# Rebalancing the cross-attention residual norm, the tail of the expert-value accumulation, and the schedule of the prompt expert picks

A Trainium2 kernel in raw Bass, reviewed for correctness before it was run.

## The reference

~~~python
import jax
import jax.numpy as jnp
from jax import lax
import numpy as np
D_MODEL = 2048
BATCH = 1
SEQ = 256
DEPTH = 1
DEC_BATCH = 1
DEC_SEQ = 32
PAST_LEN = 128
CHUNK = 64
D_CONV = 1024
CONV_WIDTH = 31
N_HEADS = 16
N_KV_HEADS = 4
HEAD_DIM = 64
GROUP = N_HEADS // N_KV_HEADS
D_ATTN = N_HEADS * HEAD_DIM
KV_DIM = N_KV_HEADS * HEAD_DIM
D_MIX = D_CONV + D_ATTN
IN_COLS = 2 * D_CONV + D_ATTN + 2 * KV_DIM
ROT_DIM = HEAD_DIM // 4
ROPE_THETA = 500000.0
WINDOW = 128
WINDOW_CHUNKS = WINDOW // CHUNK
N_MEM = 256
MEM_HEADS = 4
MEM_HEAD_DIM = 128
D_MEM = MEM_HEADS * MEM_HEAD_DIM
PEER_HEADS = 8
N_KEYS = 128
N_EXPERTS = N_KEYS * N_KEYS
PEER_DK = 256
PEER_TOPK = 16
PEER_BLOCK = 256
EPS = 1e-6
NEG = -1e30
kernel_name = "hymba_conformer_swa_peer_stream_step"
def rmsnorm(x, g):
    xf = x.astype(jnp.float32)
    y = xf * lax.rsqrt(jnp.mean(xf * xf, axis=-1, keepdims=True) + EPS)
    return (y * g.astype(jnp.float32)).astype(x.dtype)
def layernorm(x, g, b):
    xf = x.astype(jnp.float32)
    mu = jnp.mean(xf, axis=-1, keepdims=True)
    var = jnp.mean(jnp.square(xf - mu), axis=-1, keepdims=True)
    y = (xf - mu) * lax.rsqrt(var + EPS) * g.astype(jnp.float32) + b.astype(jnp.float32)
    return y.astype(x.dtype)
def partial_rope(x, pos):
    half = ROT_DIM // 2
    inv_freq = jnp.power(jnp.float32(ROPE_THETA), -(2.0 * jnp.arange(half, dtype=jnp.float32)) / ROT_DIM)
    ang = pos.astype(jnp.float32)[:, None] * inv_freq[None, :]
    cos = jnp.cos(ang)[None, :, None, :]
    sin = jnp.sin(ang)[None, :, None, :]
    xr = x[..., :ROT_DIM].astype(jnp.float32)
    x1, x2 = xr[..., :half], xr[..., half:]
    rot = jnp.concatenate([x1 * cos - x2 * sin, x2 * cos + x1 * sin], axis=-1).astype(x.dtype)
    return jnp.concatenate([rot, x[..., ROT_DIM:]], axis=-1)
def sink_gqa_attention(q, k, v, sinks, mask):
    lead = q.shape[:-3]
    tq, hd = q.shape[-3], q.shape[-1]
    qg = q.reshape(lead + (tq, N_KV_HEADS, GROUP, hd))
    s = jnp.einsum('...qkgd,...skd->...kgqs', qg, k).astype(jnp.float32) * (hd ** -0.5)
    if mask is not None:
        s = jnp.where(mask, s, NEG)
    sink = jnp.broadcast_to(sinks.astype(jnp.float32).reshape(N_KV_HEADS, GROUP, 1, 1), s.shape[:-1] + (1,))
    p = jax.nn.softmax(jnp.concatenate([s, sink], axis=-1), axis=-1)[..., :-1]
    o = jnp.einsum('...kgqs,...skd->...qkgd', p.astype(v.dtype), v)
    return o.reshape(lead + (tq, N_HEADS, hd))
def swa_prompt(q, k, v, sinks):
    b, t = q.shape[:2]
    nc = t // CHUNK
    qc = q.reshape(b, nc, CHUNK, N_HEADS, HEAD_DIM)
    def band(a):
        ac = a.reshape(b, nc, CHUNK, N_KV_HEADS, HEAD_DIM)
        ap = jnp.pad(ac, ((0, 0), (WINDOW_CHUNKS, 0), (0, 0), (0, 0), (0, 0)))
        return jnp.concatenate([ap[:, j:j + nc] for j in range(WINDOW_CHUNKS + 1)], axis=2)
    kb, vb = band(k), band(v)
    offs = jnp.repeat(jnp.arange(WINDOW_CHUNKS + 1) - WINDOW_CHUNKS, CHUNK)
    key_chunk = jnp.arange(nc)[:, None] + offs[None, :]
    mask = (key_chunk >= 0)[None, :, None, None, None, :]
    o = sink_gqa_attention(qc, kb, vb, sinks, mask)
    return o.reshape(b, t, D_ATTN)
def conformer_conv(a, hist, dw_w, dw_b, ln_g, ln_b):
    glu = a[..., :D_CONV] * jax.nn.sigmoid(a[..., D_CONV:])
    xin = jnp.concatenate([hist.astype(glu.dtype), glu], axis=1)
    y = lax.conv_general_dilated(xin, dw_w[:, None, :].astype(xin.dtype), window_strides=(1,), padding='VALID',
                                 dimension_numbers=('NWC', 'WIO', 'NWC'), feature_group_count=D_CONV)
    y = jax.nn.silu(layernorm(y + dw_b, ln_g, ln_b))
    return y, xin[:, -(CONV_WIDTH - 1):]
def memory_kv(mem, norm_mem_g, w_ck, w_cv):
    b = mem.shape[0]
    mn = rmsnorm(mem, norm_mem_g)
    mk = (mn @ w_ck).reshape(b, -1, MEM_HEADS, MEM_HEAD_DIM)
    mv = (mn @ w_cv).reshape(b, -1, MEM_HEADS, MEM_HEAD_DIM)
    return mk, mv
def cross_attention(xn, mk, mv, w_cq, w_co):
    b, t = xn.shape[:2]
    q = (xn @ w_cq).reshape(b, t, MEM_HEADS, MEM_HEAD_DIM)
    s = jnp.einsum('bqhd,bshd->bhqs', q, mk).astype(jnp.float32) * (MEM_HEAD_DIM ** -0.5)
    p = jax.nn.softmax(s, axis=-1)
    o = jnp.einsum('bhqs,bshd->bqhd', p.astype(mv.dtype), mv).reshape(b, t, D_MEM)
    return o @ w_co
def peer_ffn(xn, w_q, sub_keys, u, v):
    b, t, d = xn.shape
    n = b * t
    xf = xn.reshape(n, d)
    q = (xf @ w_q).reshape(n, PEER_HEADS, 2, PEER_DK // 2)
    s = jnp.einsum('nhpd,hpkd->nhpk', q, sub_keys).astype(jnp.float32)
    sv, si = lax.top_k(s, PEER_TOPK)
    cand = (sv[:, :, 0, :, None] + sv[:, :, 1, None, :]).reshape(n, PEER_HEADS, PEER_TOPK * PEER_TOPK)
    cidx = (si[:, :, 0, :, None] * N_KEYS + si[:, :, 1, None, :]).reshape(n, PEER_HEADS, PEER_TOPK * PEER_TOPK)
    tv, tsel = lax.top_k(cand, PEER_TOPK)
    eidx = jnp.take_along_axis(cidx, tsel, axis=-1).reshape(n, PEER_HEADS * PEER_TOPK)
    g = jax.nn.softmax(tv, axis=-1).reshape(n, PEER_HEADS * PEER_TOPK).astype(xn.dtype)
    nb = -(-n // PEER_BLOCK)
    pad = nb * PEER_BLOCK - n
    xb = jnp.pad(xf, ((0, pad), (0, 0))).reshape(nb, PEER_BLOCK, d)
    ib = jnp.pad(eidx, ((0, pad), (0, 0))).reshape(nb, PEER_BLOCK, PEER_HEADS * PEER_TOPK)
    gb = jnp.pad(g, ((0, pad), (0, 0))).reshape(nb, PEER_BLOCK, PEER_HEADS * PEER_TOPK)
    def expert_block(args):
        xt, it, gt = args
        act = jax.nn.gelu(jnp.einsum('nd,ned->ne', xt, u[it]), approximate=False) * gt
        return jnp.einsum('ne,ned->nd', act, v[it])
    y = lax.map(expert_block, (xb, ib, gb)).reshape(nb * PEER_BLOCK, d)[:n]
    return y.reshape(b, t, d)
def layer_forward(h, pos, conv_hist, swa_k_hist, swa_v_hist, mem_k, mem_v,
                  norm_mix_g, w_in, conv_dw_w, conv_dw_b, conv_ln_g, conv_ln_b, swa_sinks, w_out,
                  norm_cross_g, w_cq, w_co, norm_ffn_g, peer_wq, peer_subkeys, peer_u, peer_v):
    b, t = h.shape[:2]
    xn = rmsnorm(h, norm_mix_g)
    proj = xn @ w_in
    c0 = 2 * D_CONV
    a = proj[..., :c0]
    q = partial_rope(proj[..., c0:c0 + D_ATTN].reshape(b, t, N_HEADS, HEAD_DIM), pos)
    k = partial_rope(proj[..., c0 + D_ATTN:c0 + D_ATTN + KV_DIM].reshape(b, t, N_KV_HEADS, HEAD_DIM), pos)
    v = proj[..., c0 + D_ATTN + KV_DIM:].reshape(b, t, N_KV_HEADS, HEAD_DIM)
    if conv_hist is None:
        conv_hist = jnp.zeros((b, CONV_WIDTH - 1, D_CONV), dtype=a.dtype)
    conv_out, new_conv = conformer_conv(a, conv_hist, conv_dw_w, conv_dw_b, conv_ln_g, conv_ln_b)
    if swa_k_hist is None:
        attn_out = swa_prompt(q, k, v, swa_sinks)
        new_k, new_v = k[:, -WINDOW:], v[:, -WINDOW:]
    else:
        k_all = jnp.concatenate([swa_k_hist.astype(k.dtype), k], axis=1)
        v_all = jnp.concatenate([swa_v_hist.astype(v.dtype), v], axis=1)
        attn_out = sink_gqa_attention(q, k_all, v_all, swa_sinks, None).reshape(b, t, D_ATTN)
        new_k, new_v = k_all[:, -WINDOW:], v_all[:, -WINDOW:]
    h = h + jnp.concatenate([conv_out, attn_out], axis=-1) @ w_out
    h = h + cross_attention(rmsnorm(h, norm_cross_g), mem_k, mem_v, w_cq, w_co)
    h = h + peer_ffn(rmsnorm(h, norm_ffn_g), peer_wq, peer_subkeys, peer_u, peer_v)
    return h, new_conv, new_k, new_v
def setup_inputs(seed: int = 0) -> dict:
    key = jax.random.key(seed)
    ks = jax.random.split(key, 32)
    def nrm(k, shape, scale):
        return jax.random.normal(k, shape, jnp.float32) * scale
    def gain(k, shape):
        return 1.0 + 0.01 * jax.random.normal(k, shape, jnp.float32)
    return {
        "x_prompt": nrm(ks[0], (BATCH, SEQ, D_MODEL), 1.0),
        "x_sample": nrm(ks[1], (DEC_BATCH, DEC_SEQ, D_MODEL), 1.0),
        "mem_prompt": nrm(ks[2], (BATCH, N_MEM, D_MODEL), 1.0),
        "cache_conv": nrm(ks[3], (DEPTH, DEC_BATCH, CONV_WIDTH - 1, D_CONV), 0.5),
        "cache_swa_k": nrm(ks[4], (DEPTH, DEC_BATCH, WINDOW, N_KV_HEADS, HEAD_DIM), 1.0),
        "cache_swa_v": nrm(ks[5], (DEPTH, DEC_BATCH, WINDOW, N_KV_HEADS, HEAD_DIM), 1.0),
        "cache_mem_k": nrm(ks[6], (DEPTH, DEC_BATCH, N_MEM, MEM_HEADS, MEM_HEAD_DIM), 1.0),
        "cache_mem_v": nrm(ks[7], (DEPTH, DEC_BATCH, N_MEM, MEM_HEADS, MEM_HEAD_DIM), 1.0),
        "norm_mix_g": gain(ks[8], (DEPTH, D_MODEL)),
        "w_in": nrm(ks[9], (DEPTH, D_MODEL, IN_COLS), D_MODEL ** -0.5),
        "conv_dw_w": nrm(ks[10], (DEPTH, CONV_WIDTH, D_CONV), CONV_WIDTH ** -0.5),
        "conv_dw_b": nrm(ks[11], (DEPTH, D_CONV), 0.01),
        "conv_ln_g": gain(ks[12], (DEPTH, D_CONV)),
        "conv_ln_b": nrm(ks[13], (DEPTH, D_CONV), 0.01),
        "swa_sinks": nrm(ks[14], (DEPTH, N_HEADS), 0.5),
        "w_out": nrm(ks[15], (DEPTH, D_MIX, D_MODEL), D_MIX ** -0.5),
        "norm_cross_g": gain(ks[16], (DEPTH, D_MODEL)),
        "norm_mem_g": gain(ks[17], (DEPTH, D_MODEL)),
        "w_cq": nrm(ks[18], (DEPTH, D_MODEL, D_MEM), D_MODEL ** -0.5),
        "w_ck": nrm(ks[19], (DEPTH, D_MODEL, D_MEM), D_MODEL ** -0.5),
        "w_cv": nrm(ks[20], (DEPTH, D_MODEL, D_MEM), D_MODEL ** -0.5),
        "w_co": nrm(ks[21], (DEPTH, D_MEM, D_MODEL), D_MEM ** -0.5),
        "norm_ffn_g": gain(ks[22], (DEPTH, D_MODEL)),
        "peer_wq": nrm(ks[23], (DEPTH, D_MODEL, PEER_HEADS * PEER_DK), D_MODEL ** -0.5),
        "peer_subkeys": nrm(ks[24], (DEPTH, PEER_HEADS, 2, N_KEYS, PEER_DK // 2), (PEER_DK // 2) ** -0.5),
        "peer_u": nrm(ks[25], (DEPTH, N_EXPERTS, D_MODEL), D_MODEL ** -0.5),
        "peer_v": nrm(ks[26], (DEPTH, N_EXPERTS, D_MODEL), PEER_HEADS ** -0.5),
        "norm_final_g": gain(ks[27], (D_MODEL,)),
    }
def reference(x_prompt, x_sample, mem_prompt, cache_conv, cache_swa_k, cache_swa_v, cache_mem_k, cache_mem_v,
              norm_mix_g, w_in, conv_dw_w, conv_dw_b, conv_ln_g, conv_ln_b, swa_sinks, w_out,
              norm_cross_g, norm_mem_g, w_cq, w_ck, w_cv, w_co,
              norm_ffn_g, peer_wq, peer_subkeys, peer_u, peer_v, norm_final_g):
    pos_p = jnp.arange(x_prompt.shape[1], dtype=jnp.int32)
    pos_s = PAST_LEN + jnp.arange(x_sample.shape[1], dtype=jnp.int32)
    hp, hs = x_prompt, x_sample
    conv_p, k_p, v_p, mk_p, mv_p = [], [], [], [], []
    conv_s, k_s, v_s = [], [], []
    for l in range(DEPTH):
        lw = (norm_mix_g[l], w_in[l], conv_dw_w[l], conv_dw_b[l], conv_ln_g[l], conv_ln_b[l], swa_sinks[l], w_out[l],
              norm_cross_g[l], w_cq[l], w_co[l], norm_ffn_g[l], peer_wq[l], peer_subkeys[l], peer_u[l], peer_v[l])
        mk, mv = memory_kv(mem_prompt, norm_mem_g[l], w_ck[l], w_cv[l])
        hp, c_new, k_new, v_new = layer_forward(hp, pos_p, None, None, None, mk, mv, *lw)
        conv_p.append(c_new)
        k_p.append(k_new)
        v_p.append(v_new)
        mk_p.append(mk)
        mv_p.append(mv)
        hs, c_new, k_new, v_new = layer_forward(hs, pos_s, cache_conv[l], cache_swa_k[l], cache_swa_v[l],
                                                cache_mem_k[l], cache_mem_v[l], *lw)
        conv_s.append(c_new)
        k_s.append(k_new)
        v_s.append(v_new)
    y_prompt = rmsnorm(hp, norm_final_g)
    y_sample = rmsnorm(hs, norm_final_g)
    return (y_prompt, y_sample, jnp.stack(conv_p), jnp.stack(k_p), jnp.stack(v_p), jnp.stack(mk_p), jnp.stack(mv_p),
            jnp.stack(conv_s), jnp.stack(k_s), jnp.stack(v_s))
_drawn_inputs = setup_inputs
def setup_inputs(seed=0):
    import zlib
    import numpy as np
    out = dict(_drawn_inputs(seed))
    spreads = {}
    factors = {'norm_mix_g': 4.559,
     'conv_dw_b': 3.139,
     'conv_ln_g': 4.309,
     'conv_ln_b': 4.744,
     'swa_sinks': 64.0,
     'norm_cross_g': 8.0,
     'norm_mem_g': 5.651,
     'norm_ffn_g': 18.333,
     'norm_final_g': 31.669}
    for name, (base, spread) in spreads.items():
        noise = np.random.default_rng([zlib.crc32(name.encode()), seed]).standard_normal(out[name].shape)
        drawn = base * np.exp(spread * noise) if base else spread * noise
        out[name] = jnp.asarray(drawn.astype(out[name].dtype))
    for name, factor in factors.items():
        out[name] = (out[name] * factor).astype(out[name].dtype)
    return out
~~~

## The kernel before

This version passed the check below.

Parts that the change does not touch are left out, as marked.

~~~python
from contextlib import ExitStack, contextmanager
import concourse.bass as bass
import numpy as np
from concourse import mybir
F32 = mybir.dt.float32
F32R = mybir.dt.float32r
U32 = mybir.dt.uint32
ALU = mybir.AluOpType
ACT = mybir.ActivationFunctionType
AX = mybir.AxisListType
ds = bass.ds
P = 128
D = 2048
DT = D // P
NP_, NS = 256, 32
N = NP_ + NS
MEM = 256
CONV = 1024
CT = CONV // P
TAPS = 31
HIST = TAPS - 1
XW = HIST + NP_ + HIST + NS
YW = XW - HIST
S0 = HIST + NP_
HD = 64
CHUNK = 64
WINDOW = 128
PAST = 128
MH = 4
K16 = 16
NKEYS = 128
EPS = 1e-6
LOWEST = -3.0e38
ROT = 16
THETA = 500000.0
GLU0, VKQ0, MEM0, OUT0, CQ0, CO0, PQ0, U0, V0 = 0, 16, 28, 36, 52, 56, 60, 76, 204
SLOTS = V0 + 128
RAW = 4
AHEAD = 2
MEM_K0, MEM_STEP = 0, 4
MEM_PARTS = 8 * DT // MEM_STEP
MEM_TWICE = 12
CONV_VKQ = 3
LN_K0 = 6
SILU_K = {13: (0, 4), 15: (4, 8)}
CONV_HI_K = {14: (0, 2), 16: (2, 4), 17: (4, 6), 18: (6, 8)}
ROPE = (0, 2, 3, 4, 5, 1, 6, 7, 8, 9)
ROPE_EARLY = 5
RSTD = (1, 0, 0, 1, 0)
XROW_IT, HST_IT, TURN_S = 29, 30, 1
XROW_EVAC, HST_EVAC = 4 * XROW_IT + TURN_S + 1, 4 * HST_IT + TURN_S + 1
CO_NEXT = {8: 2, 11: 3}
NA = 32
NU = NP_ - NA
UNITS, HEADS = 18, 8
GROUP = P // NA
GROUPS = HEADS // GROUP
PICKS_A = GROUPS * K16
SAMPLE_UNIT, SAMPLE_PAIR = 16, 8
PAIR_ORDER = (0, 1, 4, 2, 5, 3, 6, 7, 8)
PICKS = 32
DC = D // 512
PQ_PARTS = {3: (0, 0), 4: (0, 1), 5: (1, 0), 6: (1, 1), 8: (2, 0), 9: (2, 1), 10: (3, 0), 11: (3, 1), 14: (8, 0)}
PQ_TOP, PQ_EXP, PQ_GATES = {6: 0, 11: 1}, {7: 0, 12: 1}, {7: 0, 12: 1}
PQ_PACK = {9: 0, 14: 1}
PQ_SUMS = {12: 8, 13: 8}
PARTS = {4: (8, 1), 5: (9, 0), 7: (9, 1), 12: (4, 0), 15: (4, 1), 17: (5, 0), 20: (5, 1), 29: (10, 0), 32: (10, 1), 35: (11, 0),
         37: (11, 1), 44: (6, 0), 47: (6, 1), 49: (7, 0), 52: (7, 1), 63: (12, 0), 65: (12, 1), 68: (13, 0), 71: (13, 1),
         79: (14, 0), 81: (14, 1), 84: (15, 0), 87: (15, 1), 101: (16, 0), 105: (16, 1), 109: (17, 0), 113: (17, 1)}
TOP = {7: 4, 20: 2, 37: 5, 52: 3, 71: 6, 87: 7, 113: 8}
EXP = {n + 1: p for n, p in TOP.items()}
GATES = {n + 2: p for n, p in TOP.items()}
PACK = {24: 2, 56: 3}
SUM_UNITS = ((1, 1), (1, 2), (1, 3), (0, 1), (1, 4), (1, 5), (0, 2), (0, 3), (1, 6), (1, 7), (0, 4), (0, 5), (0, 6), (0, 7))
SUMS = {0: 16, 1: 16, 11: 16, 23: 8, 24: 4, 25: 8, 27: 8, 28: 4, 41: 16, 43: 16, 55: 4, 56: 8, 57: 4, 59: 8, 60: 4, 61: 4,
        73: 8, 74: 4, 75: 8, 76: 4, 77: 8, 89: 4, 91: 8, 93: 4, 95: 8, 97: 4, 99: 4}
WIDE_SUMS = 3
DOT_SLOTS = list(range(10, 71, 4)) + [78, 82, 86, 90] + list(range(92, 116, 2))
A_DOTS = {n: g for g, n in enumerate(DOT_SLOTS)}
A_GELUS = {24: 0, 40: 1, 56: 2, 72: 3, 92: 4, 100: 5, 108: 6, 116: 7}
A_CHUNK = 4
WRITES = ((1, 0), (1, 1), (1, 2), (1, 3), (0, 0), (0, 1), (1, 4), (1, 5), (0, 2), (0, 3), (1, 6), (1, 7), (0, 4), (0, 5), (0, 6), (0, 7))
A_PICKS = {(1, 2): {0: (0, 1)}, (1, 3): {14: (2,)}, (0, 0): {10: (3,)}, (0, 1): {6: (4,)}, (1, 4): {0: (5,), 11: (6,)},
           (1, 5): {3: (7,), 15: (8,)}, (0, 2): {0: (9,), 5: (10,)}, (0, 3): {0: (11,), 9: (12,)}, (1, 6): {0: (13,), 11: (14,)},
           (1, 7): {3: (15,), 15: (16,)}, (0, 4): {0: (17, 18)}, (0, 5): {0: (19,), 10: (20,)},
           (0, 6): {0: (21,), 4: (22,), 9: (23,), 14: (24,)}, (0, 7): {0: (25,), 5: (26,), 11: (27,)}}
A_CELLS = {(1, 4): 0, (0, 2): 1, (1, 6): 2, (0, 4): 3, (0, 6): 4, (0, 7): 5}
V_DOTS = {2 * n: n for n in range(PICKS)}
V_GELU = 2 * PICKS
V_ADDS = {V_GELU + 1 + 13 * n // 8: n for n in range(PICKS)}
BLK = 8
NBLK = 128 // BLK
C_ID, C_ONE, C_IOTA, C_ROT, C_COS, C_SIN, C_TOK = 0, 128, 256, 384, 512, 800, 1088
C_W = 1091
Q_GMIX, Q_GCROSS, Q_GMEM, Q_GFFN, Q_GFIN, Q_CW, Q_CB, Q_LG, Q_LB, Q_SINK = 0, 16, 32, 48, 64, 80, 328, 336, 344, 352
Q_W = 364
def own_ring(g):
    return g % 2 if g < K16 else (g - K16) % 3
def ring_users(g):
    return [k for k in range(g + 1) if own_ring(k) == own_ring(g)]
class Own:
    def __init__(self, eng, sem):
        self.eng, self.sem, self.n, self.it = eng, sem, 0, 0
    def done(self, ins, by=1):
# ... lines 105 to 108 left out
    @contextmanager
    def loop(self, i, start, end, per):
        n0 = self.n
        self.it = (i - start) * per
# ... lines 113 to 130 left out
def build(nc, dr):
    swa = swa_units()
    ctx = ExitStack()
    with ctx:
        def sb(where, name, shape, dt=F32):
            return where.enter_context(nc.sbuf_tensor(name, shape, dt))
        def sem(name):
            return ctx.enter_context(nc.semaphore(name))
# ... lines 139 to 261 left out
        acc = ctx.enter_context(nc.psum_tensor("acc", [P, 4, 512], F32))
        mis = ctx.enter_context(nc.psum_tensor("mis", [P, 4, 512], F32))
# ... lines 264 to 270 left out
        ssq, sroot, srstd, stmp = sqt[:, 0:16], sqt[:, 16:20], sqt[:, 20:24], sqt[:, 24:28]
        def bcast(ap, n, axis):
            return ap.unsqueeze(axis).broadcast_to(list(ap.shape[:axis]) + [n] + list(ap.shape[axis:]))
        const_in, par_in = sem("const_in"), sem("par_in")
# ... lines 275 to 280 left out
        acc_free = sem("acc_free")
        split_hi, split_lo = sem("split_hi"), sem("split_lo")
        sq_done, sq_used = sem("sq_done"), sem("sq_used")
        stat_done, root_done, rstd_done = sem("stat_done"), sem("root_done"), sem("rstd_done")
        pool_own, dve_own = sem("pool_own"), sem("dve_own")
        gate_done, sig_done, sgr_done = sem("gate_done"), sem("sig_done"), sem("sgr_done")
        hist_in, cache_in, conv_dve = sem("hist_in"), sem("cache_in"), sem("conv_dve")
        hist_zero, eps_ready, early_out, top_ready = sem("hist_zero"), sem("eps_ready"), sem("early_out"), sem("top_ready")
        vt_done, vt_out = sem("vt_done"), sem("vt_out")
        rot_done, rope_done = sem("rot_done"), sem("rope_done")
        ln_stat, ln_mean, ln_sq, ln_var, ln_root, ln_scaled, silu_done = (
            sem("ln_stat"), sem("ln_mean"), sem("ln_sq"), sem("ln_var"), sem("ln_root"), sem("ln_scaled"), sem("silu_done"))
        sinks_ready, ln_added, ln_used = sem("sinks_ready"), sem("ln_added"), sem("ln_used")
        def att_sems(tag):
            names = ("score", "negmax", "prob", "norm", "turned", "turnout", "value", "valhi", "vallo")
            return {n: sem(f"{tag}_{n}") for n in names}
        sw, cr = att_sems("swa"), att_sems("cross")
        co_done, co_free = sem("co_done"), sem("co_free")
        smem_in, sk_in = sem("smem_in"), sem("sk_in")
        pq_score, pq_out = sem("pq_score"), sem("pq_out")
        eidx_ready, xs_ready, xrow_turned, xrow_out = sem("eidx_ready"), sem("xs_ready"), sem("xrow_turned"), sem("xrow_out")
        pick_in = [sem("pick_in0"), sem("pick_in1")]
        dot_done, sgelu_done, sact_ready, vsum_done = sem("dot_done"), sem("sgelu_done"), sem("sact_ready"), sem("vsum_done")
        hst_turned, hst_copied, hst_out, hst_in = sem("hst_turned"), sem("hst_copied"), sem("hst_out"), sem("hst_in")
        res_turned, part_in, part_sum = sem("res_turned"), sem("part_in"), sem("part_sum")
        routed, exp_done = sem("routed"), sem("exp_done")
        zeroed, zero_out, cells_ready = sem("zeroed"), sem("zero_out"), sem("cells_ready")
        xn_ready, xn_free, sums_ready = sem("xn_ready"), sem("xn_free"), sem("sums_ready")
        xs4_ready, own_ready, packed_in = sem("xs4_ready"), sem("own_ready"), sem("packed_in")
        pick_a_in = [sem("pick_a_in0"), sem("pick_a_in1"), sem("pick_a_in2")]
        dot_a_done, gelu_a_done, h_a_out = sem("dot_a_done"), sem("gelu_a_done"), sem("h_a_out")
        scattered = [sem("scattered0"), sem("scattered1")]
        half_out, gelu_done, h_out = sem("half_out"), sem("gelu_done"), sem("h_out")
        hg_in, prod_done, ah_done, act_ready = sem("hg_in"), sem("prod_done"), sem("ah_done"), sem("act_ready")
        pv_done, fin_in = sem("pv_done"), sem("fin_in")
        fin_sq, fin_sum, fin_root, y_ready, ys_ready = sem("fin_sq"), sem("fin_sum"), sem("fin_root"), sem("y_ready"), sem("ys_ready")
        ys_out = sem("ys_out")
# ... lines 318 to 346 left out
        SWA = dict(units=swa, sems=sw, scores=swa_scores, value=swa_value, result=swa_result, scale=HD ** -0.5)
        block = ctx.enter_context(nc.Block())
        @block.sync
        def _(sp):
            sp.dma_start(par[:], dr["par"]).then_inc(par_in, 16)
            for n in range(4):
                sp.dma_start(hT[:, 4 * n:4 * n + 4, :], dr["xT"][:, 4 * n:4 * n + 4, :]).then_inc(x_in[n], 16)
                if n == 0:
                    sp.dma_start(raw[:, 0], dr["w_mix"][0]).then_inc(raw_in[0], 16)
# ... lines 356 to 359 left out
            def stream(name, base, start, n_iters):
                with sp.Fori(start, n_iters) as i:
                    for s in range(4):
                        sp.wait_ge(slot_used, slot_no(base, i, s) - RAW + 1)
                        sp.dma_start(raw[:, s], dr[name][4 * i + s]).then_inc(raw_in[s], 16)
            stream("w_mix", GLU0, 1, 5)
            sp.wait_ge(slot_used, VKQ0)
            for n in range(4):
                sp.dma_start(memT[:, 4 * n:4 * n + 4, :], dr["memT"][:, 4 * n:4 * n + 4, :]).then_inc(mem_in[n], 16)
# ... lines 369 to 371 left out
            for b in range(NBLK):
                if b % 4 == 0:
                    sp.wait_ge(slot_used, MEM0 + b // 4 + 1)
                    s = b // 4
                    sp.dma_start(raw[:, s], dr["w_mem"][4 + s]).then_inc(raw_in[s], 16)
# ... lines 377 to 390 left out
            for n in range(120, 128):
                sp.wait_ge(slot_used, U0 + n - RAW + 1)
                sp.dma_start(raw[:, n % 4], dr["u"][n]).then_inc(raw_in[n % 4], 16)
                if n == 121:
# ... lines 395 to 404 left out
                if n == 124:
                    load_gates(0, 1)
            def v_iteration(i, last):
                for s in range(16):
                    b = 2 * i + s // 8
                    sp.wait_ge(slot_used, slot_no(V0, i, s, 16) - RAW + 1)
                    sp.dma_start(raw[:, s % 4], dr["v"][16 * i + s]).then_inc(raw_in[s % 4], 16)
                    if last and s >= 8:
# ... lines 413 to 423 left out
            with sp.Fori(0, NBLK // 2 - 1) as i:
                v_iteration(i, False)
            sp.wait_ge(slot_used, V0)
            sp.dma_start(gfb[:], dr["gfin"]).then_inc(fin_in, 16)
            v_iteration(NBLK // 2 - 1, True)
            for n, t in enumerate((1, 0)):
                for c in range(DC):
                    sp.wait_ge(y_ready, DC * n + c + 1)
                    sp.dma_start(dr["yp"][t, :, 512 * c:512 * c + 512], yout[:, t, 512 * c:512 * c + 512]).then_inc(out_done, 16)
            sp.wait_ge(early_out, 16 * 7)
            sp.wait_ge(out_done, 16 * 2 * DC)
            sp.wait_ge(ys_out, 16)
        @block.scalar
        def _(act):
            def hi_next(base, i, s, stride=4):
                n = s + AHEAD
                act.wait_ge(raw_in[n % 4], 16 * (base // 4 + (stride // 4) * i + n // 4 + 1))
                act.activation(wh[:, n % 4], raw[:, n % 4], ACT.Copy).then_inc(hi_done, 1)
            def split(dst, src, gain):
                act.activation(dst, src, ACT.Copy, scale=gain).then_inc(split_hi, 1)
            def one(ap):
                return ap.rearrange("p a n -> p (a n)")
            def norm_root(n, src, which, count, cols=N):
                act.wait_ge(which, count)
                if n:
                    act.wait_ge(rstd_done, n)
                act.activation(root[:, 0:cols], src[:, 0:cols], ACT.Sqrt, bias=eps[:, 0:1], scale=1.0 / D).then_inc(root_done, 1)
            act.wait_ge(par_in, 16)
            for t in range(DT):
                if t % 4 == 0:
                    act.wait_ge(x_in[t // 4], 16)
                if t == 4:
                    act.wait_ge(raw_in[0], 16)
                    act.activation(wh[:, 0], raw[:, 0], ACT.Copy).then_inc(hi_done, 1)
                split(xh[:, t, :], hT[:, t, :], par[:, Q_GMIX + t:Q_GMIX + t + 1])
            act.wait_ge(raw_in[1], 16)
            act.activation(wh[:, 1], raw[:, 1], ACT.Copy).then_inc(hi_done, 1)
            def glu_iteration(i, first=False, last=False):
                for s in range(4):
                    if not (last and s >= 4 - AHEAD):
                        hi_next(GLU0, i, s)
                    if last:
                        for t in range(4 * s, 4 * s + 4):
                            act.activation(xg[:, t, :], hT[:, t, :], ACT.Copy, scale=par[:, Q_GMIX + t:Q_GMIX + t + 1]).then_inc(xg_ready, 1)
                    if first and s == 0:
                        act.wait_ge(eps_ready, 1)
# ... lines 470 to 479 left out
            for n in range(4):
                at = slice(4 * n, 4 * n + 4)
                act.wait_ge(mem_in[n], 16)
                act.activation(memsq[:, at, :], memT[:, at, :], ACT.Square).then_inc(mem_sq, 1)
                act.wait_ge(mem_sq, n + 1)
                for m in range(4 * n, 4 * n + 4):
# ... lines 486 to 492 left out
            def attention(A, hooks):
                S, units, n = A["sems"], A["units"], len(A["units"])
                for k in range(n + 4):
                    if k in hooks:
                        hooks[k]()
                    if 0 <= k - 3 < n:
# ... lines 499 to 502 left out
                        R = un["rows"]
                        for m, (a, ln, _) in enumerate(un["pieces"]):
                            last = act.activation(probT[0:ln, 2 * m:2 * m + un["subs"], 0:R],
                                                  mis[0:ln, 2, 256 * m:256 * m + P * un["subs"]].rearrange("p (j r) -> p j r", r=P)[:, :, 0:R], ACT.Copy)
                        last.then_inc(S["turnout"], 1)
                    if 0 <= k - 4 < n:
                        act.wait_ge(S["value"], k - 3)
                        dh, _, src = A["result"](units[k - 4])
                        act.activation(dh, src, ACT.Copy).then_inc(S["valhi"], 1)
                    if k < n:
                        un, r = units[k], k % 2
                        R = un["rows"]
# ... lines 515 to 520 left out
                        if A is SWA:
                            last = act.activation(small[:, r, 8:8 + un["subs"]], small[:, r, 4:4 + un["subs"]], ACT.Exp)
                        last.then_inc(S["prob"], 1)
            def ln_squares():
                act.wait_ge(ln_mean, 2)
                for c in range(4):
                    if c >= 2:
                        act.wait_ge(ln_used, c - 1)
                    act.activation(sqb[:, c % 2], y[:, 2 * c:2 * c + 2, :], ACT.Square).then_inc(ln_sq, 1)
            def ln_rootf():
                act.wait_ge(ln_var, 1)
                act.activation(root[:], acc[:, 1, 0:N], ACT.Sqrt, bias=eps[:, 0:1], scale=1.0 / CONV).then_inc(ln_root, 1)
            def conv_silu(t0, t1):
                act.wait_ge(ln_scaled, 1)
# ... lines 535 to 551 left out
            act.wait_ge(split_lo, DT + CT)
            act.wait_ge(slot_used, OUT0)
            act.wait_ge(early_out, 16 * 7)
            with act.Fori(0, 4) as i:
# ... lines 556 to 559 left out
            def cross_exp(h):
# ... lines 561 to 564 left out
                for t, (rows, src) in enumerate(((P, mis[:, 0, 0:MEM]), (P, mis[:, 0, MEM:2 * MEM]), (NS, sample_bank(h)[0:NS, 0:MEM]))):
                    last = act.activation(cprob[0:rows, r, MEM * t:MEM * t + MEM], src, ACT.Exp, bias=small[0:rows, r, 3 + t:4 + t],
                                          scale=P ** -0.5, accum_out=small[0:rows, r, 6 + t:7 + t])
                last.then_inc(cr["prob"], 1)
            def cross_turnout(h):
                act.wait_ge(cr["turned"], h + 1)
# ... lines 571 to 581 left out
            hi_next(CQ0, 0, 2)
            cross_turnout(0)
            cross_exp(1)
            cross_hi(0)
            hi_next(CQ0, 0, 3)
            cross_turnout(1)
            cross_exp(2)
            cross_hi(1)
            hi_next(CO0, 0, 0)
            cross_turnout(2)
            cross_hi(2)
            cross_exp(3)
            hi_next(CO0, 0, 1)
            cross_turnout(3)
            cross_hi(3)
            for m in range(DT):
                act.wait_ge(co_free, m + 1)
                split(xh[:, m, :], hT[:, m, :], par[:, Q_GFFN + m:Q_GFFN + m + 1])
                if m in CO_NEXT:
                    hi_next(CO0, 0, CO_NEXT[m])
            def pq(i, first):
                for s in range(4):
                    if first and s == 0:
                        hi_next(PQ0, 0, 0)
                        hi_next(PQ0, 0, 1)
                        norm_root(3, mis[:, 2], stat_done, 2)
                    elif not (first and s == 1):
                        hi_next(PQ0, i, s)
                    if i == 3 and s == 3:
                        normal_hi()
                    if s > 0:
                        pq_scores(i, s - 1)
                    elif i > 0:
                        pq_scores(i - 1, 3)
                    if 4 * i + s in PQ_EXP:
                        softmax_exp(PQ_EXP[4 * i + s])
                    if 4 * i + s in PQ_PACK:
                        pack_rows(PQ_PACK[4 * i + s])
            def normal_hi():
                for j in range(DT):
                    if j % 4 == 0:
# ... lines 623 to 625 left out
                        else:
                            act.wait_ge(slot_used, U0)
                    split(xuh[:, j, :], xn[:, j, 0:NU], par[:, Q_GFFN + j:Q_GFFN + j + 1])
            def pq_scores(i, s):
# ... lines 630 to 644 left out
            def gelu_of(it_before):
# ... lines 646 to 648 left out
                act.dma_start(dr["h"][it_before], hbg[:, 4:8, :]).then_inc(h_out, 16)
            def u_iteration(it, gelu=True, hook=None):
                for s in range(4):
                    hi_next(U0, it, s)
# ... lines 653 to 660 left out
            def half_evac(q):
                act.wait_ge(slot_used, U0 + 2 * q + 2)
                if q >= 2:
                    act.wait_ge(acc_free, U0 + 2 * q + 2)
# ... lines 665 to 708 left out
            def act_hi(b, r):
                act.wait_ge(prod_done, b + 1)
                act.activation(ah[:, r], gin[:], ACT.Copy).then_inc(ah_done, 1)
            for it in range(1, 32):
                u_iteration(it, hook=u_hook)
            act.wait_ge(h_out, 16 * 31)
            gelu_of(31)
            def v_iteration(i, last, hook=None):
                for s in range(16):
                    if not (last and s >= 16 - AHEAD):
# ... lines 719 to 723 left out
                        hook(s)
            def pick_gelu(s):
                if s == V_GELU % 16:
                    act.wait_ge(dot_done, PICKS)
                    act.activation(hs[:, 1, :], hs[:, 0, :], ACT.Gelu).then_inc(sgelu_done, 1)
            with act.Fori(0, V_GELU // 16) as i:
                v_iteration(i, False)
            v_iteration(V_GELU // 16, False, hook=pick_gelu)
            with act.Fori(V_GELU // 16 + 1, NBLK // 2 - 1) as i:
                v_iteration(i, False)
            v_iteration(NBLK // 2 - 1, True)
            def final_root(n, rows):
                act.activation(sroot[0:rows, n:n + 1], ssq[0:rows, 12 + n:13 + n], ACT.Sqrt, bias=eps[0:rows, 0:1],
                               scale=1.0 / D).then_inc(fin_root, 1)
            act.wait_ge(part_sum, 5)
            final_root(2, NS)
            act.wait_ge(slot_used, V0)
            for n, t in enumerate((1, 0)):
                act.wait_ge(pv_done, n + 1)
                for c in range(DC):
                    act.activation(yout[:, t, 512 * c:512 * c + 512], banks[t][c], ACT.Square,
                                   accum_out=ssq[:, DC * t + c:DC * t + c + 1]).then_inc(fin_sq, 1)
                act.wait_ge(fin_sum, n + 1)
                final_root(t, P)
        @block.vector
        def _(dve):
            own = Own(dve, dve_own)
            def lo_next(base, i, s, stride=4):
                n = s + AHEAD
                dve.wait_ge(hi_done, slot_no(base, i, s, stride) + AHEAD + 1)
                dve.tensor_tensor(wl[:, n % 4], raw[:, n % 4], wh[:, n % 4].bitcast(F32), ALU.subtract).then_inc(lo_done, 1)
            def slot_ready(base, i, s, stride=4):
                dve.wait_ge(slot_used, slot_no(base, i, s, stride) + 1)
            def split(dst, src, gain, hi, count):
                dve.wait_ge(split_hi, count)
                dve.scalar_tensor_tensor(dst, src, gain, hi.bitcast(F32), ALU.mult, ALU.subtract).then_inc(split_lo, 1)
            def one(ap):
                return ap.rearrange("p a n -> p (a n)")
            def norm_recip(n, src, cols=N):
# ... lines 763 to 779 left out
            for t in range(DT):
                if t == 4:
                    dve.wait_ge(hi_done, 1)
                    dve.tensor_tensor(wl[:, 0], raw[:, 0], wh[:, 0].bitcast(F32), ALU.subtract).then_inc(lo_done, 1)
                split(xl[:, t, :], hT[:, t, :], par[:, Q_GMIX + t:Q_GMIX + t + 1], xh[:, t, :], t + 1)
            dve.wait_ge(hi_done, 2)
            dve.tensor_tensor(wl[:, 1], raw[:, 1], wh[:, 1].bitcast(F32), ALU.subtract).then_inc(lo_done, 1)
            def conv(ct, first, n0, n1):
                for n in range(n0, n1):
# ... lines 789 to 804 left out
                    else:
                        own.done(dve.scalar_tensor_tensor(cacc[:, a, :], x, w, cacc[:, a, :], ALU.mult, ALU.add))
            def glu_iteration(i, with_conv, first=False, last=False):
                for s in range(4):
                    if not (last and s >= 4 - AHEAD):
# ... lines 810 to 872 left out
            def attention(A, hooks):
                S, units, n = A["sems"], A["units"], len(A["units"])
                for k in range(n + 4):
# ... lines 876 to 898 left out
                    if 0 <= k - 1 < n:
# ... lines 900 to 908 left out
                        for j in range(m):
                            p = prob[0:R, (k - 1) % 3, 256 * j:256 * j + un["nk"]]
                            last = dve.tensor_scalar(p, p, small[0:R, r, 10 + j:11 + j], None, ALU.mult)
                        last.then_inc(S["norm"], 1)
            def ln_center():
                dve.wait_ge(ln_stat, 1)
# ... lines 915 to 1044 left out
            def route(un, part):
                S = [stok[:, un, j, :] for j in range(2)]
# ... lines 1047 to 1305 left out
        def _(pe):
# ... lines 1307 to 1387 left out
            def attention(A, hooks, fill):
                S, units, n = A["sems"], A["units"], len(A["units"])
                for k in range(n + 3):
# ... lines 1391 to 1400 left out
                    if 0 <= k - 2 < n:
                        un, r = units[k - 2], (k - 2) % 3
                        R = un["rows"]
# ... lines 1404 to 1459 left out
            def total(bank):
                pe.matmul(mis[:, bank, 0:N], ones, sqsum[:], start=True, stop=True).then_inc(stat_done, 1)
            def cross_scores(h):
                pe.wait_ge(acc_free, CQ0 + h + 5)
# ... lines 1464 to 1468 left out
                for t in range(2):
                    pe.matmul(mis[:, 0, MEM * t:MEM * t + MEM], qcT[:, h, P * t:P * t + P], mkvT[:, h, :], start=True, stop=True)
                pe.matmul(sample_bank(h)[0:NS, 0:MEM], qcT[:, h, NP_:N], smkT[:, h, :], start=True, stop=True).then_inc(cr["score"], 1)
            def cross_turn(h):
                r = h % 2
# ... lines 1474 to 1494 left out
            def co_part(m, heads):
# ... lines 1496 to 1501 left out
                if heads[-1] == MH - 1:
                    ins.then_inc(co_done if m % 4 < 3 else slot_used, 1)
            def in_query0(j):
                pe.wait_ge(split_lo, DT + CT + j + 1)
# ... lines 1506 to 1547 left out
            for m in range(6, DT):
                if m % 4 == 0:
                    pe.wait_ge(lo_done, CO0 + m // 4 + 1)
                if m >= 8:
                    pe.wait_ge(co_free, m - 7)
                co_part(m, range(MH))
            def normed(j):
# ... lines 1555 to 1568 left out
            def scores(i, s, first):
# ... lines 1570 to 1576 left out
                rows = slice(NS * (h % 4), NS * (h % 4) + NS)
                pe.matmul(mis[rows, s % 2, 2 * P:3 * P], qp[:, s % 2, NP_:N], keys, start=True, stop=True).then_inc(pq_score, 1)
            for i in range(4):
                pq(i, i == 0)
# ... lines 1581 to 1609 left out
                u_slot(31, s)
            def residual():
                pe.wait_ge(hst_copied, 4)
                for t in (1, 0):
                    for d in range(DT):
                        if t == 0 and d % 4 == 0:
                            pe.wait_ge(acc_free, V0 + 1 + d // 4)
                        ins = pe.matmul(banks[t][d // 4][:, P * (d % 4):P * (d % 4) + P], hT[:, d, P * t:P * t + P], ident,
                                        start=(d % 4 == 0), stop=False, is_transpose=True)
                ins.then_inc(res_turned, 1)
            residual()
            def v_iteration(i, last=False):
                for s in range(16):
                    g = slot_no(V0, i, s, 16)
                    r, j = s // 8, s % 8
                    if j == 0:
                        pe.wait_ge(act_ready, 2 * i + r + 1)
                    pe.wait_ge(lo_done, g + 1)
                    end = last and s == 15
                    for t in (1, 0):
                        tok = slice(P * t, P * t + P)
                        for ap, w, stop in ((ah, wh, False), (al, wh, False), (ah, wl, end)):
                            for c in range(DC):
                                ins = pe.matmul(banks[t][c], ap[:, r, j, tok], w[:, s % 4, 4 * c:4 * c + 4, :].rearrange("p a n -> p (a n)"),
                                                start=False, stop=stop)
                        if end and t == 1:
                            ins.then_inc(pv_done, 1)
                    ins.then_inc(pv_done if end else slot_used, 1)
            v_iteration(0)
            with pe.Fori(1, NBLK // 2 - 1) as i:
                v_iteration(i)
            v_iteration(NBLK // 2 - 1, last=True)
        @block.gpsimd
        def _(pool):
            own = Own(pool, pool_own)
            def one(ap):
                return ap.rearrange("p a n -> p (a n)")
            pool.wait_ge(par_in, 16)
            pool.memset(glu[:, :, 0:HIST], 0.0).then_inc(hist_zero, 1)
            for n in range(8):
                if n % 2 == 0:
                    pool.wait_ge(x_in[n // 2], 16)
                if n >= 2:
                    pool.wait_ge(sq_used, n - 1)
                src = hT[:, 2 * n:2 * n + 2, :]
                pool.tensor_tensor(sqb[:, n % 2], src, src, ALU.mult).then_inc(sq_done, 1)
# ... lines 1656 to 1669 left out
            for t in range(1, CT - 1):
# ... lines 1671 to 1673 left out
                own.done(pool.tensor_tensor(sqsum[:], y[:, 0, :] if t == 1 else sqsum[:], y[:, t, :], ALU.add))
            pool.wait_ge(slot_used, MEM0)
            pool.dma_start(ckT[:], dr["ckT"]).then_inc(cache_in, 16)
            pool.dma_start(vtok[:, 5, :], dr["cv"]).then_inc(cache_in, 16)
            pool.memset(zero[:], 0.0).then_inc(zeroed, 1)
            pool.wait_ge(conv_dve, CT)
            own.wait(0)
            pool.tensor_tensor(sqsum[:], sqsum[:], y[:, CT - 1, :], ALU.add).then_inc(ln_added, 1)
            pool.wait_ge(rope_done, ROPE.index(1) + 1)
            pool.dma_start(dr["nkv_p"], kvT[:, 0:4, P:NP_]).then_inc(early_out, 16)
# ... lines 1684 to 1702 left out
            pool.dma_start(dr["mkvT"], mkvT[:]).then_inc(early_out, 16)
            pool.wait_ge(ln_scaled, 1)
            own.done(pool.memset(sqsum[:], 0.0))
            with pool.Fori(0, 4) as i, own.loop(i, 0, 4, 8):
                for s in range(4):
                    t = one(hT[:, ds(4 * i + s, 1), :])
                    pool.wait_ge(acc_free, slot_no(OUT0, i, s) + 5)
                    own.wait(0)
                    own.done(pool.tensor_tensor(sqt[:], t, t, ALU.mult))
                    own.wait(0)
                    own.done(pool.tensor_tensor(sqsum[:], sqsum[:], sqt[:], ALU.add))
            own.wait(0)
            pool.sem_inc(sq_done, 1)
            pool.wait_ge(stat_done, 1)
            own.done(pool.memset(sqsum[:], 0.0))
            pool.wait_ge(slot_used, CO0)
            pool.dma_start(skT[:], dr["skT"]).then_inc(sk_in, 16)
            for m in range(DT):
                pool.wait_ge(co_free, m + 1)
                own.wait(0)
                own.done(pool.tensor_tensor(sqt[:], hT[:, m, :], hT[:, m, :], ALU.mult))
                own.wait(0)
                own.done(pool.tensor_tensor(sqsum[:], sqsum[:], sqt[:], ALU.add))
            own.wait(0)
            pool.sem_inc(sq_done, 1)
            pool.wait_ge(slot_used, PQ0)
            pool.wait_ge(rstd_done, 4)
            for a in range(4):
                pool.tensor_tensor(xn[:, 4 * a:4 * a + 4, :], hT[:, 4 * a:4 * a + 4, 0:NP_], bcast(rstd[:, 1, 0:NP_], 4, 1), ALU.mult).then_inc(xn_ready, 1)
            def pick(g):
                k = g % PICKS
                if g >= 2 and g < PICKS + 2:
                    pool.wait_ge(dot_done, g - 1)
                if g >= PICKS + 2:
                    pool.wait_ge(vsum_done, k - 1)
                pool.indirect_dma_start(ring[:, g % 2, :], None, dr["ur" if g < PICKS else "vr"],
                                        bass.IndirectOffsetOnAxis(ap=eidx[:, k:k + 1], axis=0)).then_inc(pick_in[g % 2], 16)
            def own_pick(g):
                a, r = g // K16, g % K16
                if g == 0:
                    pool.wait_ge(pq_score, 16)
                    pool.wait_ge(xrow_turned, 1)
# ... lines 1745 to 1749 left out
                pool.indirect_dma_start(ring_a[own_ring(g)][:], None, dr["ur"],
                                        bass.IndirectOffsetOnAxis(ap=packed[:, 0, a, r:r + 1], axis=0)).then_inc(pick_a_in[own_ring(g)], 16)
            own_cells = dr["ha"].rearrange("p j n -> (p j n)").unsqueeze(1)
            def own_hidden(c):
# ... lines 1754 to 1763 left out
                pool.wait_ge(cells_ready, PAIR_ORDER.index(pair) + 1)
                if h:
                    pool.wait_ge(scattered[t], 16 * K16 * h)
                for r in range(K16):
                    for g in A_PICKS.get((t, h), {}).get(r, ()):
                        own_pick(g)
                    to = bass.IndirectOffsetOnAxis(ap=cell[:, t, h, r:r + 1], axis=0)
                    if (t, h) in SUM_UNITS:
                        if r % 4 == 0:
                            pool.wait_ge(sums_ready, K16 * SUM_UNITS.index((t, h)) + r + 4)
                        pool.indirect_dma_start(cells_of, to, gsum[:, t, h, r:r + 1], None).then_inc(scattered[t], 16)
                    else:
                        pool.indirect_dma_start(cells_of, to, gij[:, 0, 2 * pair + h % 2, r:r + 1], None).then_inc(scattered[t], 16)
            pool.wait_ge(zero_out, 16 * (NBLK + 1))
            for t, h in WRITES:
                write_cells(t, h)
                if (t, h) in A_CELLS:
                    own_hidden(A_CELLS[t, h])
            own_pick(28)
            own_pick(29)
            own_hidden(6)
            own_pick(30)
            own_pick(31)
            own_hidden(7)
            pool.wait_ge(eidx_ready, 1)
            pool.wait_ge(routed, 1)
            pick(0)
            pick(1)
            for k in range(2, 2 * PICKS):
                if k == 3:
                    pool.wait_ge(hst_out, 16)
                    pool.wait_ge(res_turned, 1)
                    pool.dma_start(sres, dr["hst"]).then_inc(hst_in, 16)
                pick(k)
            pool.wait_ge(vsum_done, PICKS)
            for q, to in ((1, ring[0:NS, 0, :]), (2, ring[0:NS, 1, :]), (3, part3)):
                pool.dma_start(to, xrow[NS * q:NS * q + NS, :]).then_inc(part_in, 16)
# ... lines 1801 to 1832 left out
def kernel(x_prompt, x_sample, mem_prompt, cache_conv, cache_swa_k, cache_swa_v, cache_mem_k, cache_mem_v,
# ... lines 1834 to 1876 left out
    dr = {n: nc.dram_tensor("in_" + n, x.shape, F32, kind="ExternalInput").ap() for n, x in host.items()}
    for n, shape in outs.items():
        dr[n] = nc.dram_tensor("out_" + n, shape, F32, kind="ExternalOutput").ap()
    dr["h"] = nc.dram_tensor("h", (32, P, 4, NU), F32, kind="Internal").ap()
    dr["ha"] = nc.dram_tensor("h_own", (P, NKEYS, NA), F32, kind="Internal").ap()
    dr["hst"] = nc.dram_tensor("hst_rows", (NS, D), F32, kind="Internal").ap()
    dr["G"] = nc.dram_tensor("G", (NBLK, P, BLK, NP_), F32, kind="Internal").ap()
# ... lines 1884 to 1897 left out
~~~

## The change

The change shortens three stretches of the step. In the cross-output phase the squares for the FFN norm move from the Pool engine to the Scalar engine, which writes them alternately into `sqt` and `root`, so Pool only accumulates. In the last value slot the matmuls run bank by bank, so the final squares can start as soon as one PSUM bank is complete. Gathers 27 and 28 are issued a little earlier, inside the last group of cell writes, so their rows arrive before the dots that use them.

~~~diff
--- before.py
+++ after.py
@@ -82,9 +82,9 @@
 WRITES = ((1, 0), (1, 1), (1, 2), (1, 3), (0, 0), (0, 1), (1, 4), (1, 5), (0, 2), (0, 3), (1, 6), (1, 7), (0, 4), (0, 5), (0, 6), (0, 7))
 A_PICKS = {(1, 2): {0: (0, 1)}, (1, 3): {14: (2,)}, (0, 0): {10: (3,)}, (0, 1): {6: (4,)}, (1, 4): {0: (5,), 11: (6,)},
            (1, 5): {3: (7,), 15: (8,)}, (0, 2): {0: (9,), 5: (10,)}, (0, 3): {0: (11,), 9: (12,)}, (1, 6): {0: (13,), 11: (14,)},
            (1, 7): {3: (15,), 15: (16,)}, (0, 4): {0: (17, 18)}, (0, 5): {0: (19,), 10: (20,)},
-           (0, 6): {0: (21,), 4: (22,), 9: (23,), 14: (24,)}, (0, 7): {0: (25,), 5: (26,), 11: (27,)}}
+           (0, 6): {0: (21,), 4: (22,), 9: (23,), 14: (24,)}, (0, 7): {0: (25,), 5: (26,), 9: (27,), 14: (28,)}}
 A_CELLS = {(1, 4): 0, (0, 2): 1, (1, 6): 2, (0, 4): 3, (0, 6): 4, (0, 7): 5}
 V_DOTS = {2 * n: n for n in range(PICKS)}
 V_GELU = 2 * PICKS
 V_ADDS = {V_GELU + 1 + 13 * n // 8: n for n in range(PICKS)}
@@ -295,8 +295,9 @@
             names = ("score", "negmax", "prob", "norm", "turned", "turnout", "value", "valhi", "vallo")
             return {n: sem(f"{tag}_{n}") for n in names}
         sw, cr = att_sems("swa"), att_sems("cross")
         co_done, co_free = sem("co_done"), sem("co_free")
+        co_sq, co_sq_used = sem("co_sq"), sem("co_sq_used")
         smem_in, sk_in = sem("smem_in"), sem("sk_in")
         pq_score, pq_out = sem("pq_score"), sem("pq_out")
         eidx_ready, xs_ready, xrow_turned, xrow_out = sem("eidx_ready"), sem("xs_ready"), sem("xrow_turned"), sem("xrow_out")
         pick_in = [sem("pick_in0"), sem("pick_in1")]
@@ -596,8 +597,11 @@
             cross_hi(3)
             for m in range(DT):
                 act.wait_ge(co_free, m + 1)
                 split(xh[:, m, :], hT[:, m, :], par[:, Q_GFFN + m:Q_GFFN + m + 1])
+                if m >= 2:
+                    act.wait_ge(co_sq_used, m - 1)
+                act.activation((sqt, root)[m % 2][:], hT[:, m, :], ACT.Square).then_inc(co_sq, 1)
                 if m in CO_NEXT:
                     hi_next(CO0, 0, CO_NEXT[m])
             def pq(i, first):
                 for s in range(4):
@@ -738,10 +742,10 @@
             act.wait_ge(part_sum, 5)
             final_root(2, NS)
             act.wait_ge(slot_used, V0)
             for n, t in enumerate((1, 0)):
-                act.wait_ge(pv_done, n + 1)
                 for c in range(DC):
+                    act.wait_ge(pv_done, DC * n + c + 1)
                     act.activation(yout[:, t, 512 * c:512 * c + 512], banks[t][c], ACT.Square,
                                    accum_out=ssq[:, DC * t + c:DC * t + c + 1]).then_inc(fin_sq, 1)
                 act.wait_ge(fin_sum, n + 1)
                 final_root(t, P)
@@ -1624,18 +1628,25 @@
                     r, j = s // 8, s % 8
                     if j == 0:
                         pe.wait_ge(act_ready, 2 * i + r + 1)
                     pe.wait_ge(lo_done, g + 1)
-                    end = last and s == 15
+                    if last and s == 15:
+                        for t in (1, 0):
+                            tok = slice(P * t, P * t + P)
+                            for c in range(DC):
+                                wt = slice(4 * c, 4 * c + 4)
+                                pe.matmul(banks[t][c], ah[:, r, j, tok], wh[:, s % 4, wt, :].rearrange("p a n -> p (a n)"), start=False, stop=False)
+                                pe.matmul(banks[t][c], al[:, r, j, tok], wh[:, s % 4, wt, :].rearrange("p a n -> p (a n)"), start=False, stop=False)
+                                pe.matmul(banks[t][c], ah[:, r, j, tok], wl[:, s % 4, wt, :].rearrange("p a n -> p (a n)"),
+                                          start=False, stop=True).then_inc(pv_done, 1)
+                        continue
                     for t in (1, 0):
                         tok = slice(P * t, P * t + P)
-                        for ap, w, stop in ((ah, wh, False), (al, wh, False), (ah, wl, end)):
+                        for ap, w in ((ah, wh), (al, wh), (ah, wl)):
                             for c in range(DC):
                                 ins = pe.matmul(banks[t][c], ap[:, r, j, tok], w[:, s % 4, 4 * c:4 * c + 4, :].rearrange("p a n -> p (a n)"),
-                                                start=False, stop=stop)
-                        if end and t == 1:
-                            ins.then_inc(pv_done, 1)
-                    ins.then_inc(pv_done if end else slot_used, 1)
+                                                start=False, stop=False)
+                    ins.then_inc(slot_used, 1)
             v_iteration(0)
             with pe.Fori(1, NBLK // 2 - 1) as i:
                 v_iteration(i)
             v_iteration(NBLK // 2 - 1, last=True)
@@ -1717,14 +1728,15 @@
             own.done(pool.memset(sqsum[:], 0.0))
             pool.wait_ge(slot_used, CO0)
             pool.dma_start(skT[:], dr["skT"]).then_inc(sk_in, 16)
             for m in range(DT):
-                pool.wait_ge(co_free, m + 1)
-                own.wait(0)
-                own.done(pool.tensor_tensor(sqt[:], hT[:, m, :], hT[:, m, :], ALU.mult))
-                own.wait(0)
-                own.done(pool.tensor_tensor(sqsum[:], sqsum[:], sqt[:], ALU.add))
-            own.wait(0)
+                pool.wait_ge(co_sq, m + 1)
+                if m == 0:
+                    own.wait(0)
+                else:
+                    pool.wait_ge(co_sq_used, m)
+                pool.tensor_tensor(sqsum[:], sqsum[:], (sqt, root)[m % 2][:], ALU.add).then_inc(co_sq_used, 1)
+            pool.wait_ge(co_sq_used, DT)
             pool.sem_inc(sq_done, 1)
             pool.wait_ge(slot_used, PQ0)
             pool.wait_ge(rstd_done, 4)
             for a in range(4):
@@ -1778,9 +1790,8 @@
             for t, h in WRITES:
                 write_cells(t, h)
                 if (t, h) in A_CELLS:
                     own_hidden(A_CELLS[t, h])
-            own_pick(28)
             own_pick(29)
             own_hidden(6)
             own_pick(30)
             own_pick(31)
~~~

## The check

The check is the build for the chip, then a run in the instruction-level simulator with its race detector on. The run must end, and the outputs must be finite and agree with the reference within bounds. The ways it can end:

A. it passes
B. a data race: two accesses to the same memory (SBUF, PSUM or DRAM) that nothing orders, a PSUM bank conflict among them
C. a semaphore race: a wait that different increments can meet, or an increment or clear that is not ordered with a wait and can change what the wait sees
D. deadlock or hang: instructions wait on each other for ever, whether the build finds the cycle, the simulator stops, or the run times out
E. NaN or inf turns up in an output or on the way
F. wrong values: finite, but they differ from the reference by more than the check allows
G. a read of memory that was never written or still holds another tile's data, or an access out of bounds
H. the build refuses the kernel: no space, an operand or instruction that the hardware rules do not allow, or a check of the builder such as low-precision accumulation
I. the chip stops the program with an error

## The review, before the run

**Squares in the cross-output phase (least trusted).**
- The Scalar engine writes `(sqt, root)[m % 2]` and Pool reads it. Pool waits `co_sq >= m + 1`.
- For reuse, trip m waits `co_sq_used >= m - 1`. Adds 0 to m-2 raise that count to m-1, so the last reader of the same buffer has finished.
- The accumulator chain is covered. Trip 0 waits `own.wait(0)` for the memset of `sqsum`; trip m waits `co_sq_used >= m`, its own previous add.
- `pool.wait_ge(co_sq_used, DT)` precedes `sem_inc(sq_done, 1)`, so the PE total still sees all 16 adds.
- `hT[:, m, :]` is read after `act.wait_ge(co_free, m + 1)`.

**Earlier and later users of the two buffers.**
- `sqt` was last read by Pool in the output-projection loop. That loop ends with `own.wait(0)` and `sq_done`, and the PE total then raises `stat_done`, which the cross norm needs before any `co_free`.
- `root` was last used by the cross norm, in the Vector engine's `norm_recip`. The loop has no direct wait on `rstd_done`.
- The order comes through the Vector engine: the query results need that rstd before scores, cross output and `co_free` can happen. The body of `norm_recip` is not shown, so this is the weakest link. A hidden use of `root` as scratch later in the cross phase could be a race.
- Afterwards `norm_root(3, ...)` waits `stat_done >= 2`, which follows Pool's read of `root` at m = 15.
- Both buffers hold [P, N]: `root[:]` takes `acc[:, 1, 0:N]`, and `sqt[:]` took a whole `hT` row block.

**Deadlock in that phase.**
- The Scalar engine at m = 2 needs Pool's first add. Pool first waits `slot_used >= CO0`, which only needs the query slots.
- All four cross-output weight slots are split before the loop starts, and the hooks at m = 8 and 11 prepare slots 60 and 61. No cycle found.
- The two new semaphores each have one incrementing engine.

**Last value slot.**
- `pv_done` now rises eight times, t = 1 with c = 0..3, then t = 0. The Scalar waits `DC * n + c + 1` run 1..8 in the same order.
- Each `banks[t][c]` is one 512-word fp32 bank, so the Square of one bank runs beside matmuls into other banks.
- Per bank the order ah·wh, al·wh, ah·wl is unchanged, with `stop=True` last. The final slot did not raise `slot_used` before either.
- The dump into `yout` now also overlaps the t = 1 reads of `ah`, `al`, `wh` and `wl`. The old version already overlapped the t = 0 reads of the same weight slot and r = 1, j = 7 block, so an alias would almost surely have shown.
- The visible final path reaches the Vector engine through `fin_sq` and `fin_root`. A hidden waiter on the old `pv_done` counts is possible, but it would still need the statistics before scaling.

**Pick schedule.**
- Pick 27 uses ring 2, whose previous user is 24, with its dot at slot 100. Pick 28 uses ring 0, previous user 25, dot at slot 102.
- In cells (0, 7) row 12 needs 224 sums. `SUMS` plus `PQ_SUMS` total 208 + 16 = 224, and the last come at slot 99.
- Pool may now hold at row 14 until slot 102, before `own_hidden(5)`, whose gelu is at slot 100. The next gelus are at 108 and 116, so even a wait there on an earlier scatter closes no cycle.
- Dot 28 is at slot 108, after its pick can be issued. Removing the later `own_pick(28)` keeps each pick single and every ring in order.

**Numerics.** Square replaces a multiply, both in fp32. The sum order over m is unchanged.

Chances: A 90%, B 4%, C 1%, D 2%, E 0.5%, F 1%, G 0.5%, H 0.7%, I 0.3%.

Forecast: A

## The result

The version passed the check. It also gave the right result on a Trainium2 chip.

## An earlier try

An earlier version of this change failed with a data race:

~~~text
RaceCondition: Single-core race (core 0)
WRITE(ring_a0) without proper synchronization with prior op WRITE(ring_a0) that updates pick_a_in0 to 208, but this WRITE only waited on pick_a_in0 >= 192. Both are SDMA packets (numbered per (queue, engine) ring, over the whole run, in the order their producers registered them): prior is packets on SWDGE queue 0 (qPoolDynamic) engines 0,1,2,3,4,5,6,7,8,9,10,11,12,13,14,15 (#315 on engine 0); current is packets on SWDGE queue 0 (qPoolDynamic) engines 0,1,2,3,4,5,6,7,8,9,10,11,12,13,14,15 (#322 on engine 0): same ring (engine 0), but no packet from #315 up to (not including) #322 carries DMB or [cut]
Prior Instruction I-12773 :  PL DMACopy out=[dt.float32@ring_a0_set:[[2048, 128], [1, 2048]]] in=[dt.float32@in_ur_set:[[2048, 16384], [1, 2048]], dt.uint32@packed_set+28:[[64, 128], [1, 1]], R[Pool_last_index_12771]] queue=qPoolDynamic mode=Copy oob_is_err=True cce_op=AluOpType.bypass single_packet=False ant_dge_precooked=False  update:S[pick_a_in0]+=16
[cut]
~~~

From that version to this one:

~~~diff
--- before.py
+++ after.py
@@ -1785,19 +1785,18 @@
                             pool.wait_ge(sums_ready, K16 * SUM_UNITS.index((t, h)) + r + 4)
                         pool.indirect_dma_start(cells_of, to, gsum[:, t, h, r:r + 1], None).then_inc(scattered[t], 16)
                     else:
                         pool.indirect_dma_start(cells_of, to, gij[:, 0, 2 * pair + h % 2, r:r + 1], None).then_inc(scattered[t], 16)
             pool.wait_ge(zero_out, 16 * (NBLK + 1))
             for t, h in WRITES:
                 write_cells(t, h)
                 if (t, h) in A_CELLS:
                     own_hidden(A_CELLS[t, h])
-            own_pick(28)
             own_pick(29)
             own_hidden(6)
             own_pick(30)
             own_pick(31)
             own_hidden(7)
             pool.wait_ge(eidx_ready, 1)
             pool.wait_ge(routed, 1)
             pick(0)
             pick(1)
~~~

## Which parts matter

Each of these was run through the same check:

- the change without its part at lines 1628 to 1637 (from `end = last and s == 15`) of the kernel before: deadlocked ("DeadlockException: Deadlock detected! / simulate(): machine quiescent with 29 timeline(s) still parked — deadlock: /   core 0 I-13107: parked on SemWait { wait: SyncWait { sync_type: semaphore, id: 97, ant_name: Some("barrier_Pool_Activation_PE_DVE_SP_release"), wait_mode: sem_ge_imm, wait_value: Some(1), wait_reg: None }, receive_overhead_ns: 12 }")
- the change without its part at lines 1721 to 1782 (from `pool.wait_ge(co_free, m + 1)`) of the kernel before: failed with a data race ("RaceCondition: Single-core race (core 0) / WRITE(sqt) without proper synchronization with prior op WRITE(sqt) which is Activation instruction #280, but this WRITE is only synchronized with Activation instructions through #278. / Prior Instruction I-1242 : ACT Activation out=[dt.float32@sqt_set:[[288, 128], [1, 288]]] in=[dt.float32@hT_set:[[4608, 128], [1, 288]], 0, 1, 0] func=ActivationFunctionType.Square  update:S[co_sq]++1")

## Why

The change has three parts, and each one must agree with code somewhere else. The earlier try and the two partial runs each broke at least one of those agreements.

**Pick 28.** `A_PICKS` now issues it at row 14 of `(0, 7)`, so the later `own_pick(28)` had to go. The earlier try kept it, and pick 28 was gathered twice into the same ring.
- `own_ring(28)` is (28 - 16) % 3 = 0. Up to pick 28, ring 0 is used by picks 0, 2, ..., 14 and then 16, 19, 22, 25, 28, thirteen in all.
- Thirteen gathers of 16 make 208, the value that the prior write reaches in the report. That write is pick 28 itself, and its index operand sits at `packed_set+28`.
- The second write waited only for 192, which is twelve gathers, up to pick 25. Nothing ordered it after the first pick 28.

With the line removed, pick 28 is issued once, after 27 and before 29.

**The squares.** The Scalar engine now writes `(sqt, root)[m % 2]`, and Pool only adds.
- Pool's read follows the write through `pool.wait_ge(co_sq, m + 1)`.
- The buffer is written again only after `act.wait_ge(co_sq_used, m - 1)`. By then the add of trip m - 2, its last reader, has finished.
- Adds into `sqsum` are chained by `pool.wait_ge(co_sq_used, m)`, and the first one follows the memset through `own.wait(0)`.
- `pool.wait_ge(co_sq_used, DT)` holds `pool.sem_inc(sq_done, 1)` until all sixteen adds are done.

The run without the Pool part shows what happens when only one side moves. The old Pool code waits on `co_free` and writes `sqt` itself, while the Scalar engine's Square writes the same tile. The report names the Square as the earlier write to `sqt`. It does not print the later one, which by the code is Pool's multiply. That run put back the old lines 1721 to 1782 as one block, so it also brought back the second `own_pick(28)` and does not isolate the squares. The report is about `sqt`, so the squares decide it.

**The last value slot.** In the Scalar program the wait stands in the final loop: `act.wait_ge(pv_done, DC * n + c + 1)`, with values 1 to 8. In the PE program the increments stand at the end of the last `v_iteration`. The new code gives one per bank, 2 × 4 = 8, in the same order, t = 1 first.

With the old PE lines there are only two increments. The Scalar engine passes 1 and 2, then waits for 3 at n = 0, c = 2. The PE has no further increment to give, so the run stops with timelines parked. The printed wait is on a barrier of all five engines. That `pv_done` lies behind it follows from this count.

Each bank still gets `ah`·`wh`, `al`·`wh`, `ah`·`wl` in that order, so each sum is formed as before. A Square that reads `banks[t][c]` waits for that bank's last matmul, and the PE may by then work on another bank.

**What the evidence does not settle.** The reuse of `root` rests on the cross norm's `norm_recip` having finished with it before any `co_free`. That order runs through lines left out above. The passing run reported no race there, but no run tested the link alone. Dropping `own.wait(0)` at m = 0, or shortening a `co_sq_used` wait by one, was not run.

## On a chip

The old version already let the Scalar engine read the t = 1 banks while the PE wrote the t = 0 banks. The change also lets it read one PSUM bank while the PE writes another of the same `t`. The Trainium skill's page "PSUM — Partial Sum Buffer" says that different banks run clean while the same bank and quadrant raises an error, so the per-bank wait in the code matters on silicon. The version gave the right result on a Trainium2 chip; nothing shown says how that would vary over many runs or other timings.

## The review in hindsight

The review was right, and three counts decided it.
- For the picks it wrote "Removing the later `own_pick(28)` keeps each pick single and every ring in order". The earlier try failed on exactly that line.
- For the squares it followed both directions, `co_sq` for the data and `co_sq_used` for the buffer and the running sum. The run without the Pool part raced on `sqt`.
- For the last slot it matched eight increments of `pv_done` with waits 1 to 8. The run without the PE part deadlocked.

One step stayed open. On the dump into `yout` it argued that an alias "would almost surely have shown" in the old version. That is a likelihood, not a line of code: the reads of `ah` and `al` for t = 1 had not overlapped that dump before. The allocation lines that would close the point are left out above.

It named the reuse of `root` as the weakest link and gave the chain through the Vector engine. The passing run agrees with it, though no run isolates it.

## What to carry to other kernels

When an entry moves in a schedule table, search for the hand-written call that used to do the same work: a second issue of one gather into a ring may wait only for the previous user and race with the first issue. When work moves from one engine to another, change writer, reader and waits together, because a side left behind may still write the shared tile. When a completion signal becomes finer, count the increments against the largest wait; two increments against a wait for three or more park the program.
